# A change to a kernel

A Trainium2 kernel in raw Bass. Each change is traced through the code before it is run; then its result is given, and at the end why.

## The inputs

From the reference program:

~~~python
D_MODEL = 1024
BATCH = 1
SEQ = 256
DEPTH = 2
DEC_BATCH = 8
DEC_SEQ = 8
PAST_LEN = 2048
PAGE_SIZE = 128
N_MIXERS = 2
N_HGRN_LAYERS = (DEPTH + 1) // 2
N_SSM_LAYERS = DEPTH // 2
HGRN_EXPAND = 128
HGRN_HEADS = D_MODEL // HGRN_EXPAND
HGRN_DK = HGRN_EXPAND
HGRN_DV = D_MODEL // HGRN_HEADS
HGRN_FD = HGRN_HEADS * HGRN_DK
HGRN_ID = HGRN_HEADS * HGRN_DV
HGRN_CHUNK = 64
SSM_GROUP = 16
SSM_GROUPS = D_MODEL // SSM_GROUP
SSM_STATE = 64
D_FF = 2816
N_EXPERTS = 8
TOP_K = 2
D_FF_EXPERT = 2816
NORM_EPS = 1e-6
kernel_name = 'hgrn2_s5_hybrid_decoder_step'
~~~

The reference program's inputs, by name, type and shape:

~~~text
x_prompt: float32 [1, 256, 1024]
x_sample: float32 [8, 8, 1024]
state_hgrn: float32 [1, 8, 8, 128, 128]
state_ssm_re: float32 [1, 8, 64, 64]
state_ssm_im: float32 [1, 8, 64, 64]
c_prompt: float32 [1, 1024]
c_sample: float32 [8, 1024]
norm_w: float32 [2, 2, 1024]
ada_w: float32 [2, 1024, 6144]
ada_b: float32 [2, 6144]
hgrn_w_in: float32 [1, 1024, 4096]
hgrn_lb: float32 [1, 1024]
hgrn_gnorm: float32 [1, 128]
hgrn_w_out: float32 [1, 1024, 1024]
ssm_a_re: float32 [1, 64, 64]
ssm_a_im: float32 [1, 64, 64]
ssm_log_dt: float32 [1, 64]
ssm_b_re: float32 [1, 64, 64, 16]
ssm_b_im: float32 [1, 64, 64, 16]
ssm_c_re: float32 [1, 64, 16, 64]
ssm_c_im: float32 [1, 64, 16, 64]
ssm_d: float32 [1, 1024]
ssm_w_glu: float32 [1, 1024, 2048]
ffn_w_in: float32 [1, 1024, 5632]
ffn_w_out: float32 [1, 2816, 1024]
moe_w_router: float32 [1, 1024, 8]
moe_b_router: float32 [1, 8]
moe_w_in: float32 [1, 8, 1024, 5632]
moe_w_out: float32 [1, 8, 2816, 1024]
final_norm_w: float32 [1024]
~~~

## The kernel

This version passes the check below. Parts that the changes do not touch are left out, as marked.

~~~python
from contextlib import ExitStack
import concourse.bass as bass
from concourse import mybir
F32 = mybir.dt.float32
I32 = mybir.dt.int32
U32 = mybir.dt.uint32
BF16 = mybir.dt.bfloat16
F32R = mybir.dt.float32r
ALU = mybir.AluOpType
ACT = mybir.ActivationFunctionType
AX = mybir.AxisListType
P = 128
D = 1024
KT = D // P
NP = 256
NB = 8
NS = 8
T = NP + NB * NS
TT = 3
TOK = [P, P, NB * NS]
NC = 1 + NB
H = 8
LEVELS = (64, 32, 16, 8, 4, 2, 1, 0)
FF = 2816
FT = FF // P
# ... lines 26 to 37 left out
CAP = 112
# ... lines 39 to 43 left out
C_SAMPLE = 384
# ... lines 45 to 50 left out
C_W = C_SEL + 2 * NB * NS
# ... lines 52 to 59 left out
def trunk(nc, I, outs, prep, h_tokens, gate_rows, y_rows):
    with ExitStack() as ctx:
# ... lines 62 to 64 left out
        def sem(name):
            if name not in sems:
                sems[name] = ctx.enter_context(nc.semaphore(name))
            return sems[name]
        PS = ctx.enter_context(nc.psum_tensor("PS", [P, 8, 512], F32))
        const = sb("const", [P, C_W])
# ... lines 71 to 85 left out
        work = sb("work", [P, 1024])
# ... lines 87 to 166 left out
        hq, hg, hk, hf, hb = (ar(W8 * i, H, T) for i in range(5))
        hbflat = ar(W8 * 4, W8)
        o0 = 5 * W8
        hv = ar(o0, TT, D)
        hkt = ar(o0 + 3072, TT, D)
        ekq = [ar(o0 + 6144 + 1024 * i, H, P) for i in (2, 3, 0, 1)]
# ... lines 173 to 180 left out
        vmasks = [vmask, st1.rearrange("p h e -> p (h e)").rearrange("p (b e) -> p b e", b=NB)]
# ... lines 182 to 218 left out
        def bc(ap, axis, n):
            return ap.unsqueeze(axis).to_broadcast(list(ap.shape[:axis]) + [n] + list(ap.shape[axis:]))
# ... lines 221 to 225 left out
        n_mod = (8, 24, 16)
        s_mod0 = 0
        s_hin = s_mod0 + n_mod[0]
        s_mod1 = s_hin + 16
# ... lines 230 to 236 stand in the diff
        def in_slab(t, m):
            return s_fin + 12 * (t // 8) + t % 8 // 2 * 2 + m
# ... lines 239 to 249 left out
        WIDE = [1024, 1024, 768]
        PIECES = [[(0, 512), (512, w - 512)] for w in WIDE]
        DOWN = [[(0, 2), (2, 2), (4, 2), (6, 2)]] * 2 + [[(0, 2), (2, 2), (4, 1), (5, 1)]]
# ... lines 253 to 260 left out
        SIZE = [DOWN[s][q][1] * D if kind == "o" else 2 * WIDE[s] for kind, s, q in order]
        uses = [sum(1 for j in range(NSL) if j % XRING == q) for q in range(XRING)]
        eindex = {k: j for j, k in enumerate(order)}
        SHARED = eindex[("o", 0, 0)]
        SHARE = 256
# ... lines 266 to 279 left out
        units = [(i, L) for i in (2, 0, 1) for L in LEVELS if i < 2 or L < NS]
        tiles = (2, 0, 1)
        decayed = [u for u, (i, L) in enumerate(units) if L]
# ... lines 283 to 293 stand in the diff
            for half in range(2):
                mixed[q, half] = s_mod1 + len(mixed)
        turned_by = lambda u: len(pairs0) + sum(1 for x in turn_at if x <= u)
        block = ctx.enter_context(nc.Block())
        @block.sync
        def _(sp):
            def put(n, src, dst=None, more=0):
                sp.wait_ge(slab_credit, n + 1 + more)
                if dst is None:
                    dst = ring[:, n % RING, :].rearrange("p (k c) -> p k c", k=KT)
                sp.dma_start(dst, src).then_inc(slab_in[n % RING], 16)
            def load(dst, src, name):
                sp.dma_start(dst, src).then_inc(sem(name), 16)
# ... lines 307 to 319 left out
            ada = I["ada_w"].rearrange("l (k p) n -> p (l k) n", p=P)
# ... lines 321 to 338 left out
            for (q, half), n in mixed.items():
                part, at = divmod(q * 512 + half * 256, 6 * D)
# ... lines 341 to 350 left out
            sp.wait_ge(sem("state1_ready"), 2)
            sp.dma_start(outs[2].rearrange("l b h d e -> d (l b h) e"), st1).then_inc(sem("stored"), 16)
            sp.wait_ge(sem("state0_new"), H)
            sp.dma_start(outs[5].rearrange("l b h d e -> d (l b h) e"),
                         st0.rearrange("p b h e -> p (b h) e")).then_inc(sem("stored"), 16)
            sp.wait_ge(sem("stored"), 32)
            sp.wait_ge(sem("o_ready"), 2)
            load(kept_late[:, 2048:6144], prep[:, 2048:6144], "ld_kept")
            for b, nt in enumerate(BLOCKS):
# ... lines 360 to 363 left out
                for dt in range(0, KT, 2):
                    n = out_slab(b, dt)
                    put(n, fo[:, 8 * b:8 * b + nt, dt * P:dt * P + 256],
                        ring[:, n % RING, 0:nt * 256].rearrange("p (k c) -> p k c", k=nt))
# ... lines 368 to 374 stand in the diff
                    sp.wait_ge(sem("ld_kept"), 32)
                    load(kept_late[:, 6144:KEPT], prep[:, 6144:KEPT], "ld_kept")
            gw = I["ssm_w_glu"].rearrange("l (k p) n -> p (l k) n", p=P)
# ... lines 378 to 383 stand in the diff
                sp.dma_start(outs[6 + a].rearrange("l (i b) (g u) s -> (b g) (l i) (u s)", i=2, u=2),
# ... lines 385 to 387 left out
            def load_slab(j, e):
                kind, s, q = order[j % NSL]
                dst = eslab(j)[:, 0:SIZE[j % NSL]]
                if kind == "o":
                    at, nk = DOWN[s][q]
                    src = wo[:, bass.ds(e * FT + s * 8 + at, nk), :]
                else:
                    nk = 2
                    col = (FF if kind == "u" else 0) + s * 1024
                    src = wi[:, bass.ds(e * KT + q * 2, 2), col:col + WIDE[s]]
                dst = dst.rearrange("p (k c) -> p k c", k=nk)
                sp.dma_start(dst, src).then_inc(sem(f"expert_in{eslot(j)}"), 16)
            sp.wait_ge(sem("stored"), 32 + 64)
            sp.wait_ge(sem("z_ready"), KT)
            def load_expert(it, e, following):
                for j in range(XRING, NSL + (XRING if following is not None else 0)):
                    former = j - XRING if j < NSL else max(x for x in range(NSL) if eslot(x) == eslot(j))
                    sp.wait_ge(sem("expert_credit"), it * NSL + former + HRING + 1)
                    load_slab(j, e if j < NSL else following)
            n_pass = ctx.enter_context(sp.register("n_pass"))
            with sp.Fori(0, n_pass) as ps:
                sp.wait_ge(sem("y_free"), ps * NE + 1)
# ... lines 410 to 415 stand in the diff
                with sp.Fori(0, NE - 1) as e:
# ... lines 417 to 419 left out
            for i in range(TT):
                sp.wait_ge(sem("y_ready"), i + 1)
                dst = xp[:, i, :] if i < 2 else outs[1].rearrange("b t d -> (b t) d")
                sp.dma_start(dst, upper[0:TOK[i], i, :]).then_inc(sem("stored"), 16)
            sp.wait_ge(sem("stored"), 32 + 64 + 48)
        @block.tensor
        def _(pe):
# ... lines 427 to 439 left out
            for i in range(TT):
                for half in range(2):
                    if i == 2:
                        pe.wait_ge(sem("x_turned"), half + 1)
                    for k in range(4):
                        kk = half * 4 + k
                        last = tr(PS[:, 2 * (i % 2) + half, k * P:k * P + TOK[i]],
                                  xin[0:TOK[i], i, kk * P:(kk + 1) * P], TOK[i])
                    last.then_inc(sem("x_psum"), 1)
            pe.wait_ge(sem("x_turned"), 6)
# ... lines 450 to 456 stand in the diff
                for k in range(KT):
                    c = MC * (k % 4)
                    last = pe.matmul(PS[c:c + MC, bank, half * 256:half * 256 + 256], siluc[:, k, :],
                                     ring[:, n % RING, k * 256:k * 256 + 256], start=(k < 4), stop=(k >= 4))
                    if k == 0:
                        last.then_inc(slab_credit, 1)
                if half:
                    last.then_inc(sem("mod_rows_psum"), 1)
            def mod_turn(q, bank, at=0, former=1):
                pe.wait_ge(sem("mod_rows_read"), q + 1)
                if q:
                    pe.wait_ge(sem("mod_ready"), q + 1 - former)
                for c in range(4):
                    last = pe.matmul(PS[:, bank, at + c * NC:at + (c + 1) * NC], modrow[:, q % 2, c * P:(c + 1) * P],
                                     const[:, C_FOLD:C_FOLD + NC], start=True, stop=True)
                last.then_inc(sem("mod_turn_psum"), 1)
# ... lines 473 to 477 left out
                    pe.wait_ge(sem("squares"), 1)
# ... lines 479 to 487 left out
            def add_square(dt, bank):
                at = 1 + KT * (norms[0] - 1) + dt
                pe.wait_ge(sem("squares"), at + 1)
# ... lines 491 to 494 left out
            def hin_pair():
                for x, (w, z) in enumerate(((0, 0), (1, 0), (0, 1))):
                    for u in range(2):
# ... lines 498 to 508 left out
                        if x == 2:
                            last.then_inc(sem("hin_psum"), 1)
            def hin_unit(u):
# ... lines 512 to 524 left out
                last.then_inc(sem("hin_psum"), 1)
            def mats_turn(groups):
                for g in groups:
                    if g >= 4:
                        pe.wait_ge(sem("mats_turned"), g - 3)
                    src = (bexp0[0], bexp0[1], cexp[0], cexp[1])[g // 2]
# ... lines 531 to 533 left out
            def v_turn(h):
                pe.wait_ge(sem("hin_credit"), 4 + 3 * H + h + 1)
                if h >= 2:
                    pe.wait_ge(sem("hv_ready"), h - 1)
# ... lines 538 to 566 left out
            for i in range(TT):
                for half in range(2):
# ... lines 569 to 573 left out
                    last.then_inc(sem("kt_psum"), 1)
# ... lines 575 to 579 left out
            def take_bank4(name, count):
                pe.wait_ge(sem(held[0]), held[1])
                held[:] = [name, count]
            for u, (i, L) in enumerate(units):
# ... lines 584 to 588 left out
                        pe.matmul(PS[:, half, :], zero16[:, 0:P], zero16[:], start=True, stop=False, skip_group_check=True)
                if L:
# ... lines 591 to 603 stand in the diff
                        c = (h % 4) * P + s0 + L
                        last = pe.matmul(PS[s0:s0 + L, h // 4, c:c + L], kq[:, s0:s0 + L], kq[:, s0 + L:s0 + 2 * L],
                                         start=False, stop=(L == 16 and h % 4 == 3), skip_group_check=True)
                last.then_inc(sem("keys_used"), 1)
                if u in sample_at:
                    h = sample_at[u]
                    pe.wait_ge(sem("vmask_ready"), h + 1)
# ... lines 611 to 615 left out
                    last.then_inc(sem("state0_psum"), 1)
# ... lines 617 to 619 left out
                if u in mod_at:
                    if u == 0:
                        pe.wait_ge(sem("hv_ready"), H)
                    mod_rows(mod_at[u], 0, 5)
                    mod_rows(mod_at[u], 1, 5)
                if u in early:
                    cols, group = early[u]
# ... lines 627 to 629 left out
                    if e:
                        pe.wait_ge(sem("o_root"), e)
# ... lines 632 to 653 left out
                for part in range(H * n // 512):
                    op = o_part[i] + part
                    take_bank4("o_read", op + 1)
                    for h in range(part * 512 // n, (part + 1) * 512 // n):
                        at = (h * n) % 512
# ... lines 659 to 669 left out
                if i < 2:
                    if i == 0:
                        pe.wait_ge(sem("state0_new"), H)
                    for h in range(H):
                        last = pe.matmul(PS[:, 6 + h // 4, (h % 4) * P:(h % 4 + 1) * P], hkt[:, i, h * P:(h + 1) * P],
                                         hv[:, i, h * P:(h + 1) * P], start=True, stop=True)
                    last.then_inc(sem("state_psum"), 1)
            for p in range(2):
# ... lines 678 to 683 stand in the diff
                if dt >= 4:
                    pe.wait_ge(sem("hout_read"), dt - 3)
# ... lines 686 to 692 left out
                    if dt % 2 == 0 and k == 0:
                        last.then_inc(slab_credit, 1)
                last.then_inc(sem("hout_psum"), 1)
                if dt:
                    add_square(dt - 1, 5)
            add_square(KT - 1, 5)
            started = [s_fin]
            def slab_begun(ins, n):
                ins.then_inc(slab_credit, n + 1 - started[0])
                started[0] = n + 1
            def first_pair():
                for x, (w, z) in enumerate(((0, 0), (1, 0), (0, 1))):
# ... lines 705 to 747 left out
            def toeplitz():
                for k in range(KT):
                    at = (k % 4) * P
# ... lines 751 to 784 left out
            def chunk_ends(s):
                if s:
                    pe.wait_ge(sem("bu_read"), s)
                for kk in range(2):
# ... lines 789 to 791 left out
                    for a in range(2):
                        at = (kk * 2 + a) * NC5
# ... lines 794 to 819 left out
            def rows5(q):
                mod_rows(q, 0, 6)
                mod_rows(q, 1, 6)
            def turn5(q):
                mod_turn(q, 7)
# ... lines 825 to 836 left out
            rows5(19)
            rows5(20)
            turn5(18)
            turn5(19)
# ... lines 841 to 855 stand in the diff
                for m in range(2):
                    last = tr(PS[:, 7, (a * 2 + m) * P:(a * 2 + m + 1) * P],
# ... lines 858 to 861 left out
            for j in range(8):
                pair, m = j // 2, 1 - j % 2
                pe.wait_ge(sem("weights_rounded"), INU + UNITS + j + 1)
                for sub in range(2):
# ... lines 866 to 870 left out
                    for x, (w, z) in enumerate(((0, 0), (0, 1), (1, 0))):
# ... lines 872 to 875 left out
                        for k in range(KT):
                            at = k * 256 + sub * P
# ... lines 878 to 880 left out
                if m and pair:
                    add_square(2 * pair - 2, 7)
# ... lines 883 to 888 stand in the diff
                c = MC * (k % 4)
                normed(k)
                last = pe.matmul(PS[c:c + MC, 4, 0:T], wrow[:, k * NE:k * NE + MC], hT[:, k, :],
                                 start=(k < 4), stop=(k >= 4))
# ... lines 893 to 898 stand in the diff
                    if g >= 4:
                        pe.wait_ge(sem("htok_read"), g - 3)
                    for k in range(4):
                        last = turn(PS[0:TOK[i], g % 4, k * P:(k + 1) * P], hT[:, half * 4 + k, i * P:i * P + TOK[i]], P)
                    last.then_inc(sem("htok_psum"), 1)
                    g += 1
                    if g == 2:
                        pe.wait_ge(sem("parts_read"), 1)
                        for m in range(TT):
                            n = TOK[m]
                            pe.matmul(PS[0:n, 5, 16 * m:16 * m + NE], acts[:, 0, m * P:m * P + n], const[:, C_FOLD:C_FOLD + NE],
                                      start=True, stop=False)
# ... lines 911 to 916 stand in the diff
                for m in range(i):
                    pe.matmul(PS[0:n, 4, 16 * i:16 * i + NE], const[:, C_ONE:C_ONE + n], rt[:, 2, m, :],
                              start=(m == 0), stop=False)
                pe.matmul(PS[0:n, 4, 16 * i:16 * i + NE], const[0:n, C_BEFORE:C_BEFORE + n], rt[0:n, 2, i, :],
# ... lines 921 to 925 left out
            def find(it, bank):
                pe.wait_ge(sem("pick_ready"), it + 1)
                at = 4 * CAP
                for i in range(TT):
                    n = TOK[i]
                    last = pe.matmul(PS[0:CAP, bank, at:at + 2], pick[0:n, i, :], const[0:n, C_TOK + 2 * i:C_TOK + 2 * i + 2],
# ... lines 932 to 937 stand in the diff
                    find(0, 5)
                for half in range(2):
                    for k in range(4):
                        last = turn(PS[0:TOK[i], (0, 1, 2, 3, 6, 7)[g], k * P:(k + 1) * P],
# ... lines 942 to 962 left out
            def expert(it, more):
# ... lines 964 to 983 left out
                def down(s, q):
                    at, nk = DOWN[s][q]
                    j = eindex[("o", s, q)]
                    pe.wait_ge(sem("emid_ready"), it * (2 * NST) + s * 2 + at // 4 + 1)
# ... lines 988 to 1035 left out
        def _(act):
# ... lines 1037 to 1039 left out
            def squares(dt, done, count):
                at = 1 + KT * (norms[0] - 1) + dt
                act.wait_ge(sem(done), count + dt + 1)
                if dt >= 2:
                    act.wait_ge(sem("sum_psum"), at - 1)
                A(sqbuf[norms[0]][:, dt % 2, :], xT[:, dt, :], ACT.Square).then_inc(sem("squares"), 1)
            def rooted(bank):
                act.wait_ge(sem("sum_psum"), 1 + KT * norms[0])
                A(root[:], PS[:, bank, 0:T], ACT.Sqrt, bias=epst[:, 0:1], scale=1.0 / D).then_inc(sem("root_ready"), 1)
# ... lines 1049 to 1057 left out
            def mod_copy(q, bank):
                act.wait_ge(sem("mod_rows_psum"), q + 1)
                if q > 1:
                    act.wait_ge(sem("mod_turn_psum"), q - 1)
                A(modrow[:, q % 2, :], PS[:, bank, :], ACT.Copy).then_inc(sem("mod_rows_read"), 1)
            act.wait_ge(sem("x_turned"), 6)
            act.wait_ge(sem("zeros"), 1)
            A(hT[:], xT[:], ACT.Square).then_inc(sem("squares"), 1)
# ... lines 1066 to 1079 left out
            def hin_round(u):
# ... lines 1081 to 1085 left out
                if u in (2, 3):
                    act.wait_ge(sem("hin_psum"), u - 1)
                if u > 3:
                    act.wait_ge(sem("ffn_hi_used"), u - 3)
                A(nhi[u % 2], half_slab(ring, n, u % 2, KT), ACT.Copy).then_inc(sem("weights_rounded"), 1)
            def v_copy(h):
                act.wait_ge(sem("v_turned"), h + 1)
                A(hv[:, 0:2, h * P:(h + 1) * P], PS[:, 4 + h % 2, 0:2 * P].rearrange("p (i c) -> p i c", i=2), ACT.Copy)
                A(hv[0:64, 2, h * P:(h + 1) * P], PS[0:64, 4 + h % 2, 2 * P:3 * P], ACT.Copy).then_inc(sem("hv_ready"), 1)
# ... lines 1095 to 1098 left out
            for u in range(4 * H):
                if u + 2 < 4 * H:
                    hin_round(u + 2)
                if u == H:
                    A(hb, hb, ACT.Ln, bias=1.0).then_inc(sem("softplus_ready"), 1)
                if u == 2 * H:
                    act.wait_ge(sem("b_ready"), 1)
                    A(hf, hb, ACT.Exp).then_inc(sem("expb_ready"), 1)
                    A(decp, hb[:, :, NP - 1], ACT.Exp).then_inc(sem("expb_ready"), 1)
                    A(decs, hb[:, :, NP + NS - 1::NS], ACT.Exp).then_inc(sem("expb_ready"), 1)
# ... lines 1109 to 1116 left out
                act.wait_ge(sem("hin_psum"), u + 1)
                src = PS[:, u % 4, 0:T]
                if sec == 0:
                    A(hk[:, h, :], src, ACT.Sigmoid, scale=-1.0)
                    A(hb[:, h, :], src, ACT.Abs)
                    A(hf[:, h, :], src, ACT.Copy).then_inc(sem("hin_credit"), 1)
                elif sec == 1:
                    A(hq[:, h, :], src, ACT.Silu).then_inc(sem("hin_credit"), 1)
                elif sec == 2:
                    A(hg[:, h, :], src, ACT.Silu).then_inc(sem("hin_credit"), 1)
                else:
                    if h >= 2:
                        act.wait_ge(sem("v_turned"), h - 1)
                    A(acts[:, h % 2, :], src, ACT.Copy).then_inc(sem("hin_credit"), 1)
# ... lines 1131 to 1137 left out
            def decay(ap):
                nonlocal a
                act.wait_ge(sem("args_ready"), a + 1)
                A(ap, ap, ACT.Exp).then_inc(sem("decays_ready"), 1)
                a += 1
            for u, (i, L) in enumerate(units):
                n = TOK[i]
# ... lines 1145 to 1150 stand in the diff
                    act.wait_ge(sem("o_sums"), e + 1)
                    A(hf[:, :, cols].rearrange("p (c h) t -> p c h t", h=group),
                      PS[:, 6:6 + H // group, :].rearrange("p c (h t) -> p c h t", h=group), ACT.Sqrt,
                      bias=epst[:, 0:1], scale=1.0 / P).then_inc(sem("o_root"), 1)
# ... lines 1155 to 1169 left out
                if i == 0:
                    act.wait_ge(sem("state_psum"), 1)
                    A(st1.rearrange("p (c h) e -> p c (h e)", c=2), PS[:, 6:8, :], ACT.Copy).then_inc(sem("state1_ready"), 1)
                    act.wait_ge(sem("o_read"), 3)
                    for cols, group in early.values():
                        A(hb[:, :, cols], ho[:, :, cols], ACT.Square).then_inc(sem("o_squares"), 1)
            for p in range(2):
                act.wait_ge(sem("o_read"), 4 + p)
                A(hb[:, 4 * p:4 * p + 4, P:NP], ho[:, 4 * p:4 * p + 4, P:NP], ACT.Square).then_inc(sem("o_squares"), 1)
            for p in range(2):
# ... lines 1180 to 1185 stand in the diff
            def ffn_round(u, n, sub, nk):
                if sub == 0:
# ... lines 1188 to 1194 left out
                A(fhi[u % 2][:, 0:nk, :], half_slab(ring, n, sub, nk), ACT.Copy).then_inc(sem("weights_rounded"), 1)
# ... lines 1196 to 1208 left out
            act.wait_ge(sem("zeros"), 2)
            zeros = zero16[:].bitcast(F32)
            act.dma_start(y_rows.rearrange("(p r) (a c) -> p (r a) c", p=P, c=256), bc(zeros, 1, NE * ROWS // P * 4))\
                .then_inc(sem("y_stored"), 16)
            for b, nt in enumerate(BLOCKS):
                for t in range(8 * b, 8 * b + nt):
                    for m in range(2):
# ... lines 1216 to 1222 left out
                        else:
                            act.wait_ge(sem("fin_credit"), t + 1)
                            A(mparts[0][:, t - 8 * b, :], acts[:, t % 2, :], ACT.Copy).then_inc(sem("mid_rounded"), 1)
# ... lines 1226 to 1241 left out
            def ends_read(s):
# ... lines 1243 to 1245 left out
                for a in range(2):
                    for kk in range(2):
                        at = (kk * 2 + a) * NC5
# ... lines 1249 to 1254 left out
            def z_rounded(s):
                for k in range(2 * s, 2 * s + 2):
                    A(zparts[0][:, k, :], hT[:, k, :], ACT.Copy).then_inc(sem("z_ready"), 1)
            def glu_round(j):
# ... lines 1259 to 1262 left out
                A(gparts[0][:, j % GRING, :], ring[:, n % RING, :], ACT.Copy).then_inc(sem("weights_rounded"), 1)
            ends_read(0)
            act.wait_ge(sem("toep_psum"), 1)
            for half in range(2):
                A(ktoep[:, :, 4 * half:4 * half + 4, :].rearrange("p j k c -> p k j c"),
                  PS[:, 5 + half, :].rearrange("p (k j c) -> p k j c", k=4, j=CH), ACT.Copy).then_inc(sem("toep_read"), 1)
            ends_read(1)
            mod_copy(16, 6)
            mod_copy(17, 6)
            mod_copy(18, 6)
            ends_read(2)
            mod_copy(19, 6)
# ... lines 1275 to 1284 stand in the diff
                z_rounded(s)
            for j in range(GRING - 1):
# ... lines 1287 to 1289 left out
            A(fout[:, 2:6, :], PS[:, 7, :].rearrange("p (a n) -> p a n", a=4), ACT.Copy).then_inc(sem("fout_ready"), 1)
# ... lines 1291 to 1305 left out
                    glu_round(j + GRING)
# ... lines 1307 to 1313 stand in the diff
            for i in range(TT):
                for half in range(2):
                    act.wait_ge(sem("htok_psum"), g + 1)
                    A(htok[0:TOK[i], i, half * 512:half * 512 + 512], PS[0:TOK[i], g % 4, :], ACT.Copy)\
# ... lines 1318 to 1332 left out
            for half in range(2):
                A(modg[:, half * 512:half * 512 + 512], PS[0:NC, 6 + half, :], ACT.Copy).then_inc(sem("modg_read"), 1)
            act.wait_ge(sem("modg_read"), 2)
            act.dma_start(gate_rows, modg).then_inc(sem("y_stored"), 16)
            def round_slab(it, j):
# ... lines 1338 to 1340 left out
                A(whi[:, j % HRING, 0:n], eslab(j)[:, 0:n], ACT.Copy).then_inc(sem("rounded"), 1)
# ... lines 1342 to 1347 left out
            def expert(it, more):
# ... lines 1349 to 1352 left out
                def turned(s, p):
                    n = PIECES[s][p][1] // P * CAP
                    act.wait_ge(sem("turned_psum"), it * (2 * NST) + s * 2 + p + 1)
                    A(emid[0][:, p * 4 * CAP:p * 4 * CAP + n], PS[:, 4 + p, 0:n], ACT.Copy).then_inc(sem("emid_rounded"), 1)
                for j in range(LOOK, NSL + (LOOK if more else 0)):
# ... lines 1358 to 1367 left out
                    if j == NSL - 1 + LOOK:
                        act.wait_ge(sem("y_psum"), it + 1)
                        A(yexp[0:CAP, :].rearrange("p (c n) -> p c n", c=2), PS[0:CAP, 6:8, :], ACT.Copy).then_inc(sem("y_free"), 1)
                    round_slab(it, j)
                if not more:
                    act.wait_ge(sem("y_psum"), it + 1)
                    A(yexp[0:CAP, :].rearrange("p (c n) -> p c n", c=2), PS[0:CAP, 6:8, :], ACT.Copy).then_inc(sem("y_free"), 1)
# ... lines 1375 to 1399 left out
        def _(dve):
            V = nc.vector
            step = Steps(dve, sem("dve_step"))
            def tt(out, a, b, op):
                return V.tensor_tensor(out, a, b, op)
# ... lines 1405 to 1421 left out
            def residual(src, dt, gate, done, sem2=None):
# ... lines 1423 to 1430 left out
            V.memset(epst[:], EPS).then_inc(sem("zeros"), 1)
            V.memset(wrow[:, KT * NE:], 0.0)
            V.memset(zero16[:], 0.0).then_inc(sem("zeros"), 1)
# ... lines 1434 to 1448 left out
            def mod_bias(q, bank, at=0):
                dve.wait_ge(sem("mod_turn_psum"), q + 1)
                tt(mod[:, 4 * q:4 * q + 4, :], PS[:, bank, at:at + 4 * NC].rearrange("p (a c) -> p a c", a=4),
                   bc(adab[:, 4 * q:4 * q + 4], 2, NC), ALU.add).then_inc(sem("mod_ready"), 1)
# ... lines 1453 to 1479 left out
            dve.wait_ge(sem("mod_ready"), 4)
# ... lines 1481 to 1569 left out
            for u in range(2, 4 * H):
# ... lines 1571 to 1584 left out
                if u == 13:
                    sums(range(4, 8)).then_inc(sem("b_ready"), 1)
# ... lines 1587 to 1593 left out
                if u == 24:
                    dve.wait_ge(sem("b_ready"), 1)
                    dve.wait_ge(sem("prep_stored"), 16)
                    for i in range(2):
                        tt(kend[:, :, i * P:i * P + P], bc(hb[:, :, i * P + P - 1], 2, P), hb[:, :, i * P:i * P + P], ALU.subtract)
                    sv = lambda ap: ap[:, :, NP:T].rearrange("p h (b t) -> p h b t", b=NB)
                    tt(sv(kend), bc(sv(hb)[:, :, :, NS - 1], 3, NS), sv(hb), ALU.subtract).then_inc(sem("kend_args"), 1)
# ... lines 1601 to 1606 stand in the diff
                    dve.wait_ge(sem("kt_psum"), g + 1)
                    V.tensor_copy(hkt[0:TOK[i], i, half * 512:half * 512 + 512], PS[0:TOK[i], 6 + g % 2, :])\
# ... lines 1609 to 1611 left out
            def weigh(u):
                i, L = units[u]
                n = TOK[i]
                dve.wait_ge(sem("decays_ready"), decayed.index(u) + 2)
# ... lines 1616 to 1618 left out
                tt(e[:, :, :, 0:L], e[:, :, :, 0:L], k[:, :, :, 0:L], ALU.mult)
                tt(e[:, :, :, L:], e[:, :, :, L:], q[:, :, :, L:], ALU.mult).then_inc(sem("keys_ready"), 1)
            def add_level(u):
# ... lines 1622 to 1628 stand in the diff
                if not first:
                    return V.copy_predicated(out, mask.bitcast(U32), src).then_inc(sem("level_read"), 1)
# ... lines 1631 to 1636 stand in the diff
                    if units[v][1]:
                        weigh(v)
# ... lines 1639 to 1644 stand in the diff
                    if h == 0:
                        dve.wait_ge(sem("o_psum"), 1)
                        dve.wait_ge(sem("expb_ready"), 3)
                    step(tt(sl, sl, bc(decs[:, h, :], 2, P), ALU.mult))
                    dve.wait_ge(sem("state0_psum"), 1 + h)
# ... lines 1650 to 1659 stand in the diff
                dve.wait_ge(sem("level_read"), masked.index(u) + 1)
                if i == 2:
# ... lines 1662 to 1673 left out
            for p in range(2):
                dve.wait_ge(sem("o_root"), 3 + p)
                step(V.reciprocal(latest(hf, p), latest(hf, p)))
                tt(latest(hT, p), latest(hT, p), latest(hf, p), ALU.mult).then_inc(sem("o_ready"), 1)
            dve.wait_ge(sem("state_psum"), 2)
            for h in range(H):
                last = V.scalar_tensor_tensor(st1[:, h, :], st1[:, h, :], decp[:, h:h + 1],
# ... lines 1681 to 1686 stand in the diff
            norm((vecs[:, 8:16], layer_mod(0, 4)), layer_mod(0, 3))
            def ffn_rest(u, n, sub, nk):
# ... lines 1689 to 1721 left out
            def rotation_part(n):
                k, c = spread[n // 2]
                at, m = 2 ** (k - 2), min(2 ** (k - 2), 16)
# ... lines 1725 to 1823 left out
            def bias5(q):
                mod_bias(q, 7)
# ... lines 1826 to 1836 left out
            bias5(20)
            dve.wait_ge(sem("xs_ready"), 3)
# ... lines 1839 to 1846 stand in the diff
                    tt(zparts[1][:, k, :], hT[:, k, :], f32(zparts[0][:, k, :]), ALU.subtract).then_inc(sem("moving_rest"), 1)
            def glu_rest(j):
# ... lines 1849 to 1861 left out
            for j in range(8):
# ... lines 1863 to 1866 left out
                for dt in (j - 1, j):
# ... lines 1868 to 1870 left out
                        dve.wait_ge(sem("glu_credit"), 2 + dt)
                    step(tt(gated[:], acts[:, dt % 2, :], PS[:, glu_bank(j // 2, 0, dt % 2), 0:T], ALU.mult))
# ... lines 1873 to 1878 stand in the diff
            dve.wait_ge(sem("router_psum"), 2)
            for i in range(TT):
                last = V.tensor_copy(L[0:TOK[i], i, :], PS[0:TOK[i], 5, 16 * i:16 * i + NE])
# ... lines 1882 to 1890 left out
            best(one, L, 0, 1)
            step(V.scalar_tensor_tensor(l2, one, -3.0e38, L, ALU.mult, ALU.add))
            best(two_, l2, 2, 3)
# ... lines 1894 to 1899 stand in the diff
            step(last)
# ... lines 1901 to 1904 left out
            def pick_tokens(it, e):
                for i in range(TT):
                    n = TOK[i]
                    at = bass.ds(e * TT + i, 1)
# ... lines 1909 to 1911 left out
                at = bass.ds(e * TT, TT)
                V.tensor_scalar(xplacef[:, at], xplacef[:, at], -float(CAP), None, ALU.add).then_inc(sem("place_moved"), 1)
# ... lines 1914 to 1923 left out
            def gathered(it):
                for half in range(2):
                    dve.wait_ge(sem("hexp_rounded"), it * 2 + half + 1)
                    hs = slice(half * 4, half * 4 + 4)
                    tt(hexp[1][:, hs, :], PS[:, 2 * half, 0:4 * CAP].rearrange("p (k n) -> p k n", k=4),
                       f32(hexp[0][:, hs, :]), ALU.subtract).then_inc(sem("hexp_ready"), 1)
            def expert(it, e, more):
# ... lines 1931 to 1936 left out
                def turned(s, p):
# ... lines 1938 to 1940 left out
                    tt(rest, PS[:, 4 + p, 0:n], f32(rounded), ALU.subtract).then_inc(sem("emid_ready"), 1)
# ... lines 1942 to 2027 left out
        def _(pool):
            G = nc.gpsimd
            step = Steps(pool, sem("pool_step"))
            def tt(out, a, b, op):
                return G.tensor_tensor(out, a, b, op)
            for a in range(2):
# ... lines 2034 to 2064 stand in the diff
            pool.wait_ge(sem("passes_known"), 1)
            n_pass = pool.value_load(npass[0:1, 0:1], min_val=1, max_val=PASSES)
            def gather():
                G.indirect_dma_start(hrows[0:CAP, :], None, h_tokens, bass.IndirectOffsetOnAxis(slot_tok[:], 0))                    .then_inc(sem("hg_loaded"), 16)
            def share(it):
                pool.wait_ge(sem("rounded"), it * NSL + SHARED + 1)
                at = slice(SIZE[SHARED] - SHARE, SIZE[SHARED])
                tt(erest(SHARED)[:, at], eslab(SHARED)[:, at], f32(whi[:, SHARED % HRING, at]), ALU.subtract).then_inc(sem("rest2_ready"), 1)
# ... lines 2073 to 2077 left out
            def load_rows(dst, src):
                pool.dma_start(dst, src).then_inc(sem("gtok_in"), 16)
# ... lines 2080 to 2151 left out
~~~

## The check

Each version is built for the chip and then run in the instruction-level simulator with its race detector on. The run must end, and the outputs must be finite and agree with the reference within bounds. A version can fail by a data race, a semaphore race, a deadlock, NaN or inf, wrong values, a read of memory that it has not written, or a refusal by the build. The simulator fills memory that was never written with NaN and refuses most reads of bytes that still belong to an earlier tile.

## Change 1, to the kernel above

~~~diff
--- before.py
+++ after.py
@@ -230,7 +230,8 @@
         s_hout = s_mod1 + n_mod[1]
         s_fin = s_hout + 4
         s_mod2 = s_fin + 34
-        s_glu = s_mod2 + n_mod[2]
+        s_glu = s_mod2 + n_mod[2] - 4
+        s_mod3 = s_glu + 8
         BLOCKS = [8, 8, 6]
         def in_unit(t, m):
             return 24 * (t // 8) + 2 * (t % 8) + m
@@ -283,11 +284,13 @@
         masked = [u for u, (i, L) in enumerate(units) if L < 16]
         unit_end = {i: max(u for u, x in enumerate(units) if x[0] == i) + 1 for i in range(TT)}
         o_part = {2: 0, 0: 1, 1: 3}
+        level_bank = {u: 6 if units[u][0] == 1 and units[u][1] in (4, 1) else 2 for u in masked}
         sample_at = {unit_end[2] + h: h for h in range(H)}
         free_units = [u for u in range(len(units)) if u + 1 not in unit_end.values()]
         pairs0, pairs1, pairs2 = range(0, 4), range(4, 16), range(16, 24)
-        mod_at = {u: q for u, q in enumerate(pairs1)}
-        turn_at = {u: q for u, q in zip(free_units[1:], pairs1)}
+        mod_at = {u: q for u, q in zip((0, 2, 4, 6, 8, 10, 12, 14, 15, 16, 17), pairs1)}
+        turn_at = {min(f for f in free_units if f > u): q for u, q in mod_at.items()}
+        assert len(turn_at) == len(mod_at) == len(pairs1) - 1
         early = {12: (slice(0, P), 4), 13: (slice(NP, T), 8)}
         mixed = {}
         for q in pairs1:
@@ -368,7 +371,7 @@
             sp.wait_ge(sem("up_psum"), FT)
             sp.wait_ge(sem("ld_kept"), 16)
             load(kept_late[:, 0:2048], prep[:, 0:2048], "ld_kept")
-            for j in range(2 * 8):
+            for j in range(n_mod[2] - 4):
                 put(s_mod2 + j, ada[:, KT:2 * KT, 2048 + j * 256:2048 + j * 256 + 256])
                 if j == 2:
                     sp.wait_ge(sem("fout_psum"), 3 * KT)
@@ -378,6 +381,8 @@
             for j in range(8):
                 at = (1 - j % 2) * D + (j // 2) * 256
                 put(s_glu + j, gw[:, :, at:at + 256])
+            for j in range(4):
+                put(s_mod3 + j, ada[:, KT:2 * KT, 5 * D + j * 256:5 * D + j * 256 + 256])
             sp.wait_ge(sem("fout_ready"), 1)
             for a in range(2):
                 sp.dma_start(outs[3 + a].rearrange("l b (g u) s -> (l b g) (u s)", u=2), fout[0:GP, a, :]).then_inc(sem("stored"), 16)
@@ -410,6 +415,7 @@
                 for j in range(XRING):
                     if j == NX:
                         sp.wait_ge(sem("h_ready"), 4 * KT)
+                        sp.wait_ge(sem("mod_rows_psum"), 24)
                     load_slab(j, 0)
                 sp.wait_ge(sem("passes_known"), 1)
                 sp.reg_load(n_pass, npass[0:1, 0:1])
@@ -450,7 +456,7 @@
             pe.wait_ge(sem("siluc_ready"), 1)
             def mod_rows(q, half, bank):
                 n = q * 2 + half
-                n = mixed[q, half] if q in pairs1 else n + (s_mod0 if q in pairs0 else s_mod2 - 32)
+                n = mixed[q, half] if q in pairs1 else n + (s_mod0 if q in pairs0 else s_mod2 - 32 if q < 22 else s_mod3 - 44)
                 if half == 0 and q:
                     pe.wait_ge(sem("mod_rows_read"), q)
                 arrived(n)
@@ -591,13 +597,15 @@
                     b = decayed.index(u)
                     pe.wait_ge(sem("keys_ready"), b + 1)
                 if u in masked and masked.index(u):
-                    pe.wait_ge(sem("level_read"), masked.index(u))
+                    pe.wait_ge(sem("level_read"), masked.index(u) - (i == 1 and L < 8))
+                    if level_bank[u] == 6:
+                        pe.wait_ge(sem("o_root"), len(early))
                 for h in range(H):
                     kq = ekq[b % 4][:, h, 0:n] if L else None
                     if u in masked:
                         keys, queries = (kq, kq) if L else (x[:, h, i * P:i * P + n] for x in (hk, hq))
                         at = h * n
-                        last = pe.matmul(PS[0:n, 2 + at // 512, at % 512:at % 512 + n], keys, queries, start=True,
+                        last = pe.matmul(PS[0:n, level_bank[u] + at // 512, at % 512:at % 512 + n], keys, queries, start=True,
                                          stop=True, skip_group_check=True)
                         continue
                     for s0 in range(0, P, 2 * L):
@@ -678,6 +686,10 @@
                 pe.wait_ge(sem("o_squares"), 3 + p)
                 pe.matmul(PS[:, 2 + p, :], const[:, C_ONE:C_ONE + P], hb[:, 4 * p:4 * p + 4, P:NP], start=True, stop=True)\
                     .then_inc(sem("o_sums"), 1)
+            mod_rows(pairs1[-1], 0, 5)
+            mod_rows(pairs1[-1], 1, 5)
+            take_bank4("mod_ready", len(pairs0) + len(pairs1))
+            mod_turn(pairs1[-1], 4)
             pe.wait_ge(sem("o_root"), 4)
             for dt in range(KT):
                 n = s_hout + dt // 2
@@ -841,15 +853,11 @@
             outputs(1)
             chunk_ends(3)
             rows5(21)
-            rows5(22)
             turn5(20)
             turn5(21)
             outputs(2)
-            rows5(23)
-            turn5(22)
-            turn5(23)
             outputs(3)
-            pe.wait_ge(sem("mod_ready"), 24)
+            pe.wait_ge(sem("mod_ready"), 22)
             pe.wait_ge(sem("xs_ready"), 4)
             for a in range(2):
                 tr(PS[0:GP, 6, a * P:a * P + P], fin[a][:, 0, :], P)
@@ -883,6 +891,10 @@
                     add_square(2 * pair - 1, 7)
             add_square(KT - 2, 7)
             add_square(KT - 1, 7)
+            for q in (22, 23):
+                mod_rows(q, 0, 3)
+                mod_rows(q, 1, 3)
+            mod_turn(22, 0)
             pe.sem_inc(sem("expert_credit"), HRING - 1)
             pe.wait_ge(sem("ld_late"), 48)
             for k in range(KT):
@@ -893,6 +905,7 @@
             last.then_inc(sem("router_psum"), 1)
             def turn(out, in_, k):
                 return pe.transpose(out, in_, ident[0:k, 0:k])
+            pe.wait_ge(sem("mod_ready"), 23)
             g = 0
             for i in range(TT):
                 for half in range(2):
@@ -911,6 +924,7 @@
                             last = pe.matmul(PS[0:n, 5, 16 * m:16 * m + NE], const[0:1, C_ONE:C_ONE + n], br[:],
                                              start=False, stop=True)
                         last.then_inc(sem("router_psum"), 1)
+            mod_turn(23, 7)
             pe.wait_ge(sem("chosen"), 1)
             for i in range(TT):
                 n = TOK[i]
@@ -932,6 +946,7 @@
                                      start=(i == 0), stop=(i == TT - 1))
                 last.then_inc(sem("slot_psum"), 1)
             pe.wait_ge(sem("htok_read"), 6)
+            pe.wait_ge(sem("mod_ready"), 24)
             g = 0
             for i in range(TT):
                 if i == 2:
@@ -1145,6 +1160,17 @@
                 for v in range(0 if u == 0 else u + 2, min(u + 3, len(units))):
                     if units[v][1]:
                         decay(ekq[decayed.index(v) % 4][:, :, 0:TOK[units[v][0]]])
+                if u + 1 in sample_at:
+                    h = sample_at[u + 1]
+                    if h == 0:
+                        act.wait_ge(sem("hv_ready"), H)
+                        act.wait_ge(sem("kt_psum"), 2 * TT)
+                    if h >= 2:
+                        act.wait_ge(sem("state0_psum"), h - 1)
+                    for b in range(NB):
+                        last = A(vmasks[h % 2][0:64, b, :], hv[0:64, 2, h * P:(h + 1) * P], ACT.Copy,
+                                 scale=const[0:64, C_SAMPLE + b:C_SAMPLE + b + 1])
+                    last.then_inc(sem("vmask_ready"), 1)
                 if u - 1 in early:
                     cols, group = early[u - 1]
                     e = list(early).index(u - 1)
@@ -1180,6 +1206,7 @@
                 act.wait_ge(sem("o_sums"), 3 + p)
                 A(hf[:, 4 * p:4 * p + 4, P:NP], PS[:, 2 + p, :].rearrange("p (h t) -> p h t", h=4), ACT.Sqrt,
                   bias=epst[:, 0:1], scale=1.0 / P).then_inc(sem("o_root"), 1)
+            mod_copy(pairs1[-1], 5)
             for dt in range(KT):
                 squares(dt, "hout_read", 0)
             rooted(5)
@@ -1275,10 +1302,8 @@
             mod_copy(20, 6)
             ends_read(3)
             mod_copy(21, 6)
-            mod_copy(22, 6)
             gelus(0)
             gelus(1)
-            mod_copy(23, 6)
             gelus(2)
             act.wait_ge(sem("xs_ready"), 4)
             for s in range(3):
@@ -1307,7 +1332,9 @@
             for dt in (KT - 2, KT - 1):
                 squares(dt, "glu_credit", 2)
             rooted(7)
+            mod_copy(22, 3)
             shifted(layer_mod(1, 3))
+            mod_copy(23, 3)
             act.wait_ge(sem("router_psum"), 1)
             A(acts[:, 0, :], PS[:, 4, 0:T], ACT.Copy).then_inc(sem("parts_read"), 1)
             g = 0
@@ -1601,6 +1628,20 @@
                 if u == 28:
                     dve.wait_ge(sem("decays_ready"), 1)
                     tt(kend, kend, hk, ALU.mult).then_inc(sem("kend_ready"), 1)
+            def args(u):
+                i, L = units[u]
+                n = TOK[i]
+                b = decayed.index(u)
+                if b >= 4:
+                    dve.wait_ge(sem("keys_used"), decayed[b - 4] + 1)
+                e, x = (ap.rearrange("p h (b w) -> p h b w", w=2 * L) for ap in
+                        (ekq[b % 4][:, :, 0:n], hb[:, :, i * P:i * P + n]))
+                middle = bc(x[:, :, :, L - 1], 3, L)
+                tt(e[:, :, :, 0:L], middle, x[:, :, :, 0:L], ALU.subtract)
+                tt(e[:, :, :, L:], x[:, :, :, L:], middle, ALU.subtract).then_inc(sem("args_ready"), 1)
+            dve.wait_ge(sem("hin_psum"), 4 * H)
+            for u in range(3):
+                args(u)
             g = 0
             for i in range(TT):
                 for half in range(2):
@@ -1622,7 +1663,8 @@
                 i, L = units[u]
                 n = TOK[i]
                 dve.wait_ge(sem("keys_used"), u + 1)
-                src = PS[0:n, 2:2 + H * n // 512, :].rearrange("p c x -> p (c x)").rearrange("p (h t) -> p h t", h=H)
+                at = level_bank[u]
+                src = PS[0:n, at:at + H * n // 512, :].rearrange("p c x -> p (c x)").rearrange("p (h t) -> p h t", h=H)
                 mask = bc(const[0:n, C_ID:C_ID + n] if L == 0 else lmask[0:n, LEVELS.index(L) - 3, 0:n], 1, H)
                 first = not units[u - 1][0] == i or u - 1 not in masked if u else True
                 out = scores[0:n, :, 0:n]
@@ -1631,6 +1673,9 @@
                 if i != 2:
                     dve.wait_ge(sem("o_psum"), o_part[i])
                 return tt(out, src, mask, ALU.mult).then_inc(sem("level_read"), 1)
+            pair_of = lambda e, m, w: (e, slice(w * m, w * m + w))
+            root_parts = {14: [pair_of(0, 0, 2)], 15: [pair_of(0, 1, 2)], 16: [pair_of(0, 2, 2)], 17: [pair_of(0, 3, 2)],
+                          18: [pair_of(1, 0, 4)], 19: [pair_of(1, 1, 4)]}
             for u, (i, L) in enumerate(units):
                 n = TOK[i]
                 for v in range(0 if u == 0 else u + 1, min(u + 2, len(units))):
@@ -1639,6 +1684,8 @@
                 if u - 1 in masked and u != unit_end.get(units[u - 1][0]):
                     add_level(u - 1)
                     dve.wait_ge(sem("level_read"), masked.index(u - 1) + 1)
+                if u + 3 < len(units) and units[u + 3][1]:
+                    args(u + 3)
                 if u in sample_at:
                     h = sample_at[u]
                     sl = st0[:, :, h, :]
@@ -1650,10 +1697,10 @@
                     tt(sl, sl, PS[:, 6:8, :].rearrange("p c (b e) -> p (c b) e", b=4), ALU.add).then_inc(sem("state0_new"), 1)
                 if u in turn_at:
                     mod_bias(turn_at[u], 4)
-                if u - 2 in early:
-                    cols, group = early[u - 2]
-                    dve.wait_ge(sem("o_root"), list(early).index(u - 2) + 1)
-                    V.reciprocal(hf[:, :, cols], hf[:, :, cols])
+                for e, heads in root_parts.get(u, ()):
+                    cols = list(early.values())[e][0]
+                    dve.wait_ge(sem("o_root"), e + 1)
+                    V.reciprocal(hf[:, heads, cols], hf[:, heads, cols])
                 if u + 1 != unit_end[i]:
                     continue
                 add_level(u)
@@ -1681,6 +1728,8 @@
                                               PS[:, 6 + h // 4, (h % 4) * P:(h % 4 + 1) * P], ALU.mult, ALU.add)
             last.then_inc(sem("state1_ready"), 1)
             for dt in range(KT):
+                if dt == 2:
+                    mod_bias(pairs1[-1], 4)
                 dve.wait_ge(sem("hout_psum"), dt + 1)
                 residual(PS[:, dt % 4, :], dt, layer_mod(0, 2), sem("hout_read"))
             dve.wait_ge(sem("hout_read"), KT)
@@ -1839,8 +1888,6 @@
             boundary(3)
             bias5(21)
             y_out(2)
-            bias5(22)
-            bias5(23)
             def z_rests(s):
                 for k in range(2 * s, 2 * s + 2):
                     dve.wait_ge(sem("z_ready"), k + 1)
@@ -1873,6 +1920,7 @@
                     residual(gated[:], dt, layer_mod(1, 2), sem("glu_credit"))
             dve.wait_ge(sem("glu_credit"), 2 + KT)
             norm((vecs[:, 24:32], layer_mod(1, 4)), layer_mod(1, 3))
+            mod_bias(22, 0)
             dve.wait_ge(sem("stored"), 32 + 64)
             step(V.memset(rt, 0.0))
             L, one, chosen, gate, place, l2, t1, t2, two_ = (rt[:, r] for r in range(9))
@@ -1894,6 +1942,7 @@
             tt(chosen, one, two_, ALU.add).then_inc(sem("chosen"), 1)
             dve.wait_ge(sem("chosen"), 1)
             tt(rm[:, 4, :], rm[:, 2, :], rm[:, 0, :], ALU.subtract).then_inc(sem("second_less_first"), 1)
+            mod_bias(23, 7)
             dve.wait_ge(sem("router_psum"), 3)
             for i in range(TT):
                 last = V.tensor_copy(place[0:TOK[i], i, :], PS[0:TOK[i], 4, 16 * i:16 * i + NE])
@@ -2034,31 +2083,6 @@
                 G.memset(bexp0[a], 0.0).then_inc(sem("bexp_zero"), 1)
             pool.wait_ge(sem("mats_turned"), 8)
             pool.dma_start(prep, kept_early).then_inc(sem("prep_stored"), 16)
-            pool.wait_ge(sem("b_ready"), 1)
-            pool.wait_ge(sem("zeros"), 2)
-            pool.wait_ge(sem("hin_psum"), 3 * H + 4)
-            for u, (i, L) in enumerate(units):
-                n = TOK[i]
-                if L:
-                    b = decayed.index(u)
-                    if b == 2:
-                        pool.wait_ge(sem("hin_psum"), 4 * H)
-                    if b >= 4:
-                        pool.wait_ge(sem("keys_used"), decayed[b - 4] + 1)
-                    e, x = (ap.rearrange("p h (b w) -> p h b w", w=2 * L) for ap in
-                            (ekq[b % 4][:, :, 0:n], hb[:, :, i * P:i * P + n]))
-                    middle = bc(x[:, :, :, L - 1], 3, L)
-                    tt(e[:, :, :, 0:L], middle, x[:, :, :, 0:L], ALU.subtract)
-                    tt(e[:, :, :, L:], x[:, :, :, L:], middle, ALU.subtract).then_inc(sem("args_ready"), 1)
-                if u in sample_at:
-                    h = sample_at[u]
-                    if h == 0:
-                        pool.wait_ge(sem("hv_ready"), H)
-                        pool.wait_ge(sem("kt_psum"), 2 * TT)
-                    if h >= 2:
-                        pool.wait_ge(sem("state0_psum"), h - 1)
-                    tt(vmasks[h % 2][0:64], bc(hv[0:64, 2, h * P:(h + 1) * P], 1, NB), bc(const[0:64, C_SAMPLE:C_SAMPLE + NB], 2, P),
-                       ALU.mult).then_inc(sem("vmask_ready"), 1)
             pool.wait_ge(sem("bpow_psum"), 4 * (CH - 1))
             pool.wait_ge(sem("h_ready"), 3 * KT)
             tt(magk, bc(mag4, 2, NPC), bc(const[:, C_KEEP + P:C_KEEP + P + NPC], 1, GP), ALU.mult).then_inc(sem("magk_ready"), 1)
~~~

### Trace

1. The hunks in order.
- Slab map: `s_glu` moves down 4; new `s_mod3 = s_glu + 8`.
- Schedule: `level_bank` is added (banks 6-7 for some levels), `mod_at` has 11 entries, `turn_at` is derived from it.
- SP: 12 ada slabs, then 8 glu, then 4 ada; a new wait on `mod_rows_psum` 24 precedes expert slab `NX`.
- PE: slab index in `mod_rows`, `level_read` count, `o_root` wait, row pair 15 after the units, row pairs 22 and 23 after glu (banks 3, 0, 7).
- ACT: vmasks move here, with matching `mod_copy` calls.
- DVE: `args` moves here, the reciprocals are split, the bias calls move.
- Pool: its args and vmask loop goes, with waits on `b_ready`, `zeros`, `hin_psum`, `keys_used`, `hv_ready`, `kt_psum` and `state0_psum`.

2. Units. i=2 gives 0-3, i=0 gives 4-11, i=1 gives 12-19. `free_units` omits 3, 11 and 19. Rows at 0,2,4,6,8,10,12,14,15,16,17 carry q=4..14. Turns fall at 1,4,5,7,9,12,13,15,16,17,18, all distinct, so 11 = 12 - 1 and the assert holds. At unit 15 the turn of q=11 is printed ahead of the rows of q=12, and `mod_rows` waits for the previous copy. No count is skipped.

3. Could the relaxed level wait overwrite an unread bank? Masked indices for units 15..19 are 9..13, and waits are 9, 9, 10, 11, 12. Unit 17 reuses banks 2-3 of unit 15, whose read makes `level_read` 10. Unit 18 reuses 6-7 of unit 16 (11). Unit 19 reuses 2-3 of unit 17 (12). Each wait matches. Unit 16 first takes 6-7 from the early sums, and `pe.wait_ge(sem("o_root"), len(early))` waits for both Sqrt reads. ACT reaches the second at its iteration 14, after decay 16, whose args DVE wrote at its iteration 13; there is no cycle. `add_level` reads `at = level_bank[u]`, the same banks.

4. Does the i=1 state matmul overwrite unit 18's scores in bank 6? DVE reads unit 18 before unit 19, and completed scores feed the o matmuls that precede it. The exact PE wait is in left-out lines; the visible dataflow gives the order.

5. `args` on DVE. Decayed is 0,1,2,4..10,12..18. The preamble writes b=0..2. Iteration 0 adds none (unit 3 has L=0), 1 adds unit 4, and 2 adds unit 5, waiting `keys_used` 1. Iteration 9 adds unit 12 (b=10), waiting for unit 7, count 8. Iteration 15 adds unit 18 (b=16), waiting for unit 14, count 15. PE unit 14 needs weigh(14) from DVE iteration 13, already issued. ACT decays u+2 at iteration u, and DVE writes that unit's args at iteration u-1. The four-deep `ekq` never blocks itself.

6. Were Pool's waits carried over? DVE waits `hin_psum` 32, stronger than Pool's 28 for b<2. It waited `b_ready` and `prep_stored` at u=24, and `prep_stored` follows `mats_turned` 8. `zeros` come from DVE itself. Pool's next work waits `h_ready` 3*KT, much later.

7. Vmask on ACT. At ACT iteration 3, h=0 waits `hv_ready` 8 (a semaphore wait against ACT's own writes) and `kt_psum` 6. At iteration 5, h=2 waits `state0_psum` 1, from PE unit 4, which needs only vmask 1 and weigh(4). At iteration 10, h=7 waits `state0_psum` 6, from PE unit 9. `vmasks[1]` is st1, copied by ACT only after `state_psum` 1, behind PE unit 11's read. The scale is a [64,1] operand per b, and the Trainium skill's ScalarE page allows a per-partition scale with any table; shape [64,128] matches. The value equals hv times the same `C_SAMPLE` column.

8. Reciprocals. For e=0, head pairs 0..3 run at 14..17; for e=1, halves run at 18 and 19. All 8 heads are covered once, each after `o_root` e+1. The last precedes `add_level(19)` and the `level_read` 14 wait, so later readers follow a completed DVE instruction.

9. Pair 15. PE writes bank 5 after `mod_rows_read` 15. `mod_turn` waits 16, so `add_square(...,5)` follows ACT's copy. `take_bank4` waits the former holder. DVE reads bank 4 at dt=2, while the residual's `layer_mod(0, 2)` needs only q=4,5. PE at dt=7 waits `hout_read` 4, issued after that bias, so later bank 4 writes are ordered. q=15 belongs to layer 1's scale, used later. ACT's matching copy stands after the Sqrts, and PE issues the rows before waiting `o_root` 4.

10. Late slabs. q<22 maps to s_mod2+0..11; q=22,23 map to s_mod3+0..3. Columns run to 5120, then 5*D = 5120 onwards. They agree in order with SP. Do the last four puts stall for glu credits? The glu credit lines and RING are left out; no printed line shows a shortage. Lowering the mid-kernel wait to `mod_ready` 22 still covers turn 21 in bank 7.

11. Late banks. Rows 22 in bank 3 follow `add_square(KT - 1, 7)`, whose square waits `glu_credit` 10, so all glu reads are over. Rows 23 wait for copy 22. PE's htok turns wait `mod_ready` 23, which frees bank 0. Is bank 3 overwritten at g=3 before `mod_copy(23, 3)`? At g==2 PE waits `parts_read` 1, which ACT issues after that copy: closed. The same wait puts `mod_turn(23, 7)` behind rooted(7). Bank 7 is reused only after `mod_ready` 24.

12. Cycle check at the end: ACT copies 22 before `shifted`, DVE norm needs only q=18..21, and PE posts rows 24 before the router. PE turns 23 before waiting `chosen`; DVE adds bias 23 after posting it. Expert slabs from `NX` wait for 24 row pairs, so none overwrites a late ring slab. Whether siluc, modrow or adab share space with late buffers is in left-out lines.

13. No printed access fails. The riskiest is the bank 3 reuse at g=3, closed by `pe.wait_ge(sem("parts_read"), 1)`. What remains is unseen aliasing and credits, so the forecast is a pass.

Verdict before the run: it passes the check (chance of passing: 77 in 100).

### Result

The version passed the check. It also gave the right result on a Trainium2 chip.

## Why change 1 passed

A near version failed with a data race:

~~~text
RaceCondition: Single-core race (core 0)
WRITE(work) without proper synchronization with prior op READ(work) which is PE instruction #1624, but this WRITE is only synchronized with PE instructions through #1622.
Prior Instruction I-2741 :  PE Matmult wait:S[mod_ready]>=15 out=[dt.float32@PS_set+2048:[[4096, 128], [1, 9]]] in=[dt.float32@const_set+842:[[986, 128], [1, 9]], dt.float32@work_set+512:[[1024, 128], [1, 128]]] start_tensor_calc=True stop_tensor_calc=True tile_size=(128, 128) tile_position=(0, 0) 
[cut]
~~~

From that version to this one:

~~~diff
--- before.py
+++ after.py
@@ -689,4 +689,6 @@
             mod_rows(pairs1[-1], 0, 5)
             mod_rows(pairs1[-1], 1, 5)
+            take_bank4("mod_ready", len(pairs0) + len(pairs1))
+            mod_turn(pairs1[-1], 4)
             pe.wait_ge(sem("o_root"), 4)
             for dt in range(KT):
@@ -706,6 +708,4 @@
                 if dt:
                     add_square(dt - 1, 5)
-                if dt == 1:
-                    mod_turn(pairs1[-1], 4)
             add_square(KT - 1, 5)
             started = [s_fin]
~~~

The place where it could most easily have broken is pair 15's turn. `mod_turn` reads `modrow`. The message shows that read as `work_set+512`, so `modrow` shares bytes with `work`.

In the near version the call stood in the `hout` loop under `if dt == 1`, after that trip's `last.then_inc(sem("hout_psum"), 1)`. The matmul named waits `mod_ready` 15, which fits the first matmul of `mod_turn(15)`. The later write to `work` was ordered with PE only through #1622, two instructions earlier. The cut message hides the writer. Likely it is work of the `hout` phase ordered by an earlier `hout_psum` or `sum_psum` increment.

Here `take_bank4(...)` and `mod_turn(pairs1[-1], 4)` stand before `pe.wait_ge(sem("o_root"), 4)` and the loop. The Trainium skill's TensorE page says matmuls start and complete in program order, so every `hout_psum` increment follows the four turn matmuls, and a writer that waits for one is ordered after the read.

The deciding rule comes from the message and the code: a reused buffer whose last reader is on another engine may be overwritten only by a writer whose wait covers that reader. The race is the simulator's finding. Damage on a chip from the near version is not run.

The trace in hindsight. The forecast was right, but no step closed the real risk. Step 9 placed pair 15 correctly and checked banks 4 and 5, not the `modrow` bytes. Step 12 left `modrow` sharing open, for late buffers only.

Step 2 is false in "the turn of q=11 is printed ahead": PE's turn call is in left-out lines, and only DVE's `mod_bias(turn_at[u], 4)` is printed. Step 7 is false in "needs only vmask 1 and weigh(4)": PE must first pass unit 3, which waits `level_read` 3.

Step 4 rested on unseen waits, as did step 10's slab credits. The pass settles both doubts, and step 12's sharing, for the simulator's check; the chip run gave right values.

To carry over. When a PE read of a staging buffer is moved past matmuls that post a semaphore, check whether that buffer's bytes are reused and whether each later writer's wait covers the moved read, as well as its PSUM banks.
